# A change to a kernel

A Trainium2 kernel in raw Bass. Each change is traced through the code before it is run; then its result is given, and at the end why.

## The inputs

From the reference program:

~~~python
D_MODEL = 1024
BATCH = 1
SEQ = 512
DEPTH = 2
N_MIXERS = 2
D_FF = 2816
EPS = 1e-6
A_HEADS = 4
A_DK = 128
A_DV = 256
A_QK = A_HEADS * A_DK
A_V = A_HEADS * A_DV
A_CONV = 4
A_CHUNK = 64
A_PROJ = 2 * A_QK + 2 * A_V + 2 * A_HEADS
B_HEADS = 4
B_DH = 128
B_DV = 2 * B_DH
B_QK = B_HEADS * 2 * B_DH
B_V = B_HEADS * B_DV
B_PROJ = 2 * B_QK + B_V
ROPE_THETA = 500000.0
ROPE_DIM = B_DH // 4
Q_BLOCK = 128
N_A = (DEPTH + 1) // 2
N_B = DEPTH // 2
kernel_name = "hybrid_mlstm_diffattn_macaron_adaln"
_drawn_inputs = setup_inputs
def setup_inputs(seed: int = 0) -> dict:
    key = jax.random.key(seed)
    ks = jax.random.split(key, 24)
    f32 = jnp.float32
    def nrm(k, shape, scale):
        return jax.random.normal(k, shape, f32) * scale
    x = nrm(ks[0], (BATCH, SEQ, D_MODEL), 1.0)
    c = nrm(ks[1], (BATCH, D_MODEL), 1.0)
    offs = jax.random.randint(ks[2], (BATCH, 1), 0, 1024, dtype=jnp.int32)
    positions = (offs + jnp.arange(SEQ, dtype=jnp.int32)[None, :]).astype(jnp.int32)
    ada_w = nrm(ks[3], (DEPTH, D_MODEL, 9 * D_MODEL), 0.3 * D_MODEL ** -0.5)
    ada_base = jnp.zeros((DEPTH, 3, 3, D_MODEL), f32).at[:, :, 2, :].set(1.0)
    ada_b = (ada_base + nrm(ks[4], (DEPTH, 3, 3, D_MODEL), 0.02)).reshape(DEPTH, 9 * D_MODEL)
    norm_g = 1.0 + nrm(ks[5], (DEPTH, 3, D_MODEL), 0.02)
    ffn_w13 = nrm(ks[6], (DEPTH, 2, D_MODEL, 2 * D_FF), D_MODEL ** -0.5)
    ffn_w2 = nrm(ks[7], (DEPTH, 2, D_FF, D_MODEL), D_FF ** -0.5)
    a_w_in = nrm(ks[8], (N_A, D_MODEL, A_PROJ), D_MODEL ** -0.5)
    a_conv_w = nrm(ks[9], (N_A, A_CONV, 2 * A_QK), A_CONV ** -0.5)
    a_conv_b = nrm(ks[10], (N_A, 2 * A_QK), 0.02)
    i_bias = nrm(ks[11], (N_A, A_HEADS), 0.1)
    f_bias = jnp.linspace(3.0, 6.0, A_HEADS, dtype=f32)[None, :] + nrm(ks[12], (N_A, A_HEADS), 0.1)
    a_b_if = jnp.concatenate([i_bias, f_bias], axis=-1)
    a_norm_g = 1.0 + nrm(ks[13], (N_A, A_V), 0.02)
    a_w_out = nrm(ks[14], (N_A, A_V, D_MODEL), A_V ** -0.5)
    b_w_in = nrm(ks[15], (N_B, D_MODEL, B_PROJ), D_MODEL ** -0.5)
    b_lam = nrm(ks[16], (N_B, 4, B_DH), 0.1)
    b_norm_g = 1.0 + nrm(ks[17], (N_B, B_DV), 0.02)
    b_w_out = nrm(ks[18], (N_B, B_V, D_MODEL), B_V ** -0.5)
    final_g = 1.0 + nrm(ks[19], (D_MODEL,), 0.02)
    return {"x": x, "c": c, "positions": positions, "ada_w": ada_w, "ada_b": ada_b,
            "norm_g": norm_g, "ffn_w13": ffn_w13, "ffn_w2": ffn_w2,
            "a_w_in": a_w_in, "a_conv_w": a_conv_w, "a_conv_b": a_conv_b, "a_b_if": a_b_if,
            "a_norm_g": a_norm_g, "a_w_out": a_w_out,
            "b_w_in": b_w_in, "b_lam": b_lam, "b_norm_g": b_norm_g, "b_w_out": b_w_out,
            "final_g": final_g}
def setup_inputs(seed=0):
    import zlib
    import numpy as np
    out = dict(_drawn_inputs(seed))
    spreads = {}
    factors = {'a_conv_b': 8.0, 'a_norm_g': 12.773, 'b_norm_g': 23.937, 'final_g': 7.907}
    for name, (base, spread) in spreads.items():
        noise = np.random.default_rng([zlib.crc32(name.encode()), seed]).standard_normal(out[name].shape)
        drawn = base * np.exp(spread * noise) if base else spread * noise
        out[name] = __import__('jax').numpy.asarray(drawn.astype(out[name].dtype))
    for name, factor in factors.items():
        out[name] = (out[name] * factor).astype(out[name].dtype)
    return out
~~~

## The kernel

This version passes the check below. Parts that the changes do not touch are left out, as marked.

~~~python
import math
from contextlib import ExitStack
import numpy as np
import concourse.bass as bass
from concourse import mybir
F32 = mybir.dt.float32
F32R = mybir.dt.float32r
I32 = mybir.dt.int32
ALU = mybir.AluOpType
ACT = mybir.ActivationFunctionType
AX = mybir.AxisListType
P = 128
D = 1024
S = 512
FF = 2816
KT = D // P
FT = FF // P
# ... lines 18 to 24 left out
SUBS = 3 * LAYERS
ROPE_DIM = DK // 4
# ... lines 27 to 30 left out
SLOTS = 4
RAWS = 2
W2_SPLIT = (6, 6, 5, 5)
W2_START = (0, 6, 12, 17)
N13 = 2 * FT
NW2 = 4 * KT
UNITS_FFN = N13 + NW2
UNITS_A = 8 + 1 + 8 + 8 + 8
UNITS_B = 16 + 8 + 8
U_F0 = 0
U_A = U_F0 + UNITS_FFN
U_F1 = U_A + UNITS_A
U_F2 = U_F1 + UNITS_FFN
U_B = U_F2 + UNITS_FFN
U_F3 = U_B + UNITS_B
U_FFN = (U_F0, U_F1, U_F2, U_F3)
# ... lines 47 to 56 left out
T_FFN = (T_F0, T_F1, T_F2, T_F3)
# ... lines 58 to 67 left out
SQUARES = (KT + 1, KT + 4, KT + 1, KT + 1, KT + 4, KT + 1)
SQ_BASE = tuple(sum(SQUARES[:r]) for r in range(SUBS))
ADD_BASE = tuple(SQ_BASE[r] + r for r in range(SUBS))
Q_F0 = 0
Q_A = Q_F0 + 2 * KT
# ... lines 73 to 75 left out
Q_B = Q_F2 + 2 * KT
Q_B_OUT = Q_B + 2 * KT
Q_F3 = Q_B_OUT + KT
Q_RESULT = Q_F3 + 2 * KT
Q_IN = (Q_F0, Q_A, Q_F1, Q_F2, Q_B, Q_F3, Q_RESULT)
# ... lines 81 to 83 left out
LATE_FFN = 6
# ... lines 85 to 92 stand in the diff
                  ("conv_w", TAPS * 8), ("conv_b", 8), ("a_norm_g", 8), ("b_norm_g", 2), ("lam", 4)):
# ... lines 94 to 96 left out
TWO_PI = 2.0 * math.pi
def two_pi_parts(step):
    rest, parts = step * TWO_PI, []
    for _ in range(4):
        scale = 2.0 ** (10 - math.floor(math.log2(rest)))
        part = math.floor(rest * scale) / scale
        parts.append(part)
        rest -= part
    return parts
def build_trunk(nc, xT, c_row, cols, gate_bias, rope_rows, positions, ada, w13, w2, wa, wb, out):
    ctx = ExitStack()
    with ctx:
        def sem(name):
            return ctx.enter_context(nc.semaphore(name))
        top = [(nc.sbuf_base + 63) // 64 * 64]
        def at(name, shape, dt, offset):
            return nc.alloc_sbuf_tensor_at(name, shape, dt, offset=offset)
# ... lines 114 to 120 left out
        raw = [place(f"raw{i}", [P, 1024]) for i in range(RAWS)]
        w_hi = [place(f"w_hi{i}", [P, 1024], F32R) for i in range(SLOTS)]
        w_lo = [place(f"w_lo{i}", [P, 1024], F32R) for i in range(SLOTS)]
        buf = [place(f"buf{i}", [P, S]) for i in range(2)]
        sq = place("sq", [P, S])
        sumsq = place("sumsq", [P, S])
        rstd = place("rstd", [P, S])
        ada_region = top[0]
        ada_raw = [place(f"ada_raw{i}", [P, 1024]) for i in range(2)]
        cond = place("cond", [P, D])
        region = top[0]
        g_hi = place("g_hi", [P, FT, S], F32R)
        g_lo = place("g_lo", [P, FT, S], F32R)
        region_end = top[0]
        col = place("col", [P, N_COLS])
        ada_v = place("ada_v", [P, SLICES, KT])
# ... lines 137 to 139 left out
        ones = place("ones", [P, P])
# ... lines 141 to 152 left out
        rope_row = place("rope_row", [ROPE_DIM, 2])
# ... lines 154 to 163 left out
        def carve(parts, start, end):
            made = []
            for name, shape in parts:
                made.append(at(name, shape, F32, start))
                start += int(np.prod(shape[1:])) * 4
            assert start <= end, (parts, start - end)
            return made
        early_ada, x_sq = carve(
            [("early_ada", [P, EARLY * KT, 1024]), ("x_sq", [P, KT, S])],
            region, region_end)
        a_qk, a_v, a_o, a_h, neg_m, exp_m = carve(
            [("a_qk", [P, 8, S]), ("a_v", [P, ST, 1024]), ("a_o", [P, 8, S]), ("a_h", [P, 8, S]),
             ("neg_m", [P, HEADS, S]), ("exp_m", [P, HEADS, S])], region, region_end)
        rows = at("rows", [HEADS, 8, S], F32, region + 3 * 16384)
        WT_OFF = (0, 512, 896, 1152)
        a_wt = carve([("a_wt0", [P, 1280]), ("a_wt1", [P, 1280])], ada_region, region)
        b_qk, b_v, b_o, b_at0, b_at1, b_cos, b_sin, b_rot, b_tmp = carve(
            [("b_qk", [P, 16, S]), ("b_v", [P, ST, 1024]), ("b_o", [P, 8, S]),
             ("b_at0", [P, ST, S]), ("b_at1", [P, ST, S]),
             ("b_cos", [ROPE_DIM, S]), ("b_sin", [ROPE_DIM, S]), ("b_rot", [ROPE_DIM, S]),
             ("b_tmp", [ROPE_DIM, S])], region, region_end)
        b_at = (b_at0, b_at1)
        b_p = carve([("b_p0", [P, 2, S]), ("b_p1", [P, 2, S])], ada_region, region)
        pos_i = at("pos_i", [ROPE_DIM, S], I32, ada_region + 8192)
        acc = ctx.enter_context(nc.psum_tensor("acc", [P, 4, S], F32))
        outp = ctx.enter_context(nc.psum_tensor("outp", [P, 2, S], F32))
        stat = ctx.enter_context(nc.psum_tensor("stat", [P, S], F32))
        aux = ctx.enter_context(nc.psum_tensor("aux", [P, S], F32))
        raw_loaded = [sem(f"raw_loaded{i}") for i in range(RAWS)]
        hi_ready = sem("hi_ready")
        lo_ready = sem("lo_ready")
        unit_done = sem("unit_done")
        half_done = sem("half_done")
        acc_free = [sem(f"acc_free{i}") for i in range(4)]
        out_free = [sem(f"out_free{i}") for i in range(2)]
        sq_done = sem("sq_done")
        sq_added = sem("sq_added")
        stat_done = sem("stat_done")
        std_ready = sem("std_ready")
# ... lines 203 to 211 left out
        early_loaded = [sem(f"early_loaded{i}") for i in range(EARLY * KT // 2)]
# ... lines 213 to 219 stand in the diff
        small_loaded = sem("small_loaded")
        pos_loaded = sem("pos_loaded")
# ... lines 222 to 250 left out
        trig_arg = sem("trig_arg")
        trig_ready = sem("trig_ready")
# ... lines 253 to 273 left out
        def tok(half):
            return slice(half * H2, (half + 1) * H2)
# ... lines 276 to 281 left out
        def _(sp):
            def load_unit(u, src, n=1024):
                base, more = u
# ... lines 285 to 340 stand in the diff
                    sp.dma_start(out[k:k + 4, :, tok(half)].rearrange("k p s -> p k s"),
                                 x[:, k:k + 4, tok(half)]).then_inc(stored, 16)
            sp.wait_ge(stored, 16 * 4)
        @block.gpsimd
        def _(pool):
# ... lines 346 to 352 left out
            pool.affine_select(out=ident[:, :], in_=ident[:, :], compare_op=ALU.not_equal, fill=1.0,
                               base=0, pattern=[[-1, P]], channel_multiplier=1).then_inc(pool_consts, 1)
            pool.affine_select(out=mask_st[:, :], in_=mask_st[:, :], compare_op=ALU.is_ge, fill=MASKED,
                               base=0, pattern=[[1, P]], channel_multiplier=-1).then_inc(pool_consts, 1)
            pool.affine_select(out=mask_ts[:, :], in_=mask_ts[:, :], compare_op=ALU.is_ge, fill=MASKED,
                               base=0, pattern=[[-1, P]], channel_multiplier=1).then_inc(pool_consts, 1)
# ... lines 359 to 391 stand in the diff
                pe.matmul(bank, a_hi, b_hi, start=start, stop=False)
                pe.matmul(bank, a_hi, b_lo, start=False, stop=False)
# ... lines 394 to 438 left out
            def v_half(U, T, first):
                for m in range(4):
# ... lines 441 to 448 left out
                    last.then_inc(unit_done, 1)
            def v_product(bank, tt, k, s):
                t, n = slice(tt * P, tt * P + P), k % 2 * 512
                return three(bank, h_hi[:, k, t], h_lo[:, k, t], w_hi[s][:, n:n + 512],
# ... lines 453 to 465 stand in the diff
                pe.matmul(rstd_bank(half), ones[:, :], rstd[:, tok(half)], start=True, stop=True)\
                  .then_inc(rstd_spread, 1)
            def ffn(p):
                U, T, W = U_FFN[p], T_FFN[p], U_FFN[p] + N13
# ... lines 470 to 698 left out
            pe.wait_ge(pool_consts, 6)
# ... lines 700 to 707 stand in the diff
            ffn(1)
            ffn(2)
# ... lines 710 to 712 left out
        def _(act):
            def high_part(base, more=0, n=1024):
                act.wait_ge(raw_loaded[base % RAWS], 16 * (base // RAWS + 1) + (16 // RAWS) * more)
                if base >= SLOTS:
                    act.wait_ge(unit_done, base + more - SLOTS + 1)
                act.activation(w_hi[base % SLOTS][:, 0:n], raw[base % RAWS][:, 0:n], ACT.Copy)\
                   .then_inc(hi_ready, 1)
            def split_high(q, k, t=slice(0, S), bias=None):
# ... lines 721 to 723 left out
                else:
                    ins = act.activation(h_hi[:, k, t], buf[k % 2][:, t], ACT.Identity,
# ... lines 726 to 744 stand in the diff
                        high_part(U + k // 2)
                if n:
                    root(n, 1)
                for k in range(KT):
                    split_high(Q_IN[n] + KT + k, k, tok(1), ada_v[:, 3 * n, :])
# ... lines 750 to 754 left out
                def step(i, more):
                    for j in range(2):
                        u, f = U + 4 * i + 2 * j, 2 * i + j
                        F = FT * p + f
                        act.wait_ge(unit_done, u + 1 + 4 * more)
                        if F >= 2:
                            act.wait_ge(g_lo_ready, F - 1 + 2 * more)
                        act.activation(buf[j][:, :], acc[:, 2 * j, :], ACT.Silu)\
                           .then_inc(acc_free[2 * j], 1)
                        high_part(u + 4, 4 * more)
                        act.wait_ge(acc_free[2 * j + 1], T[2 * j + 1] + i + 1 + more)
                        dst = g_hi[:, f, :] if isinstance(more, int) else \
                            g_hi[:, bass.ds(2 * more + f, 1), :].rearrange("p a s -> p (a s)")
                        act.activation(dst, buf[j][:, :], ACT.Copy).then_inc(g_hi_ready, 1)
                        high_part(u + 5, 4 * more)
# ... lines 770 to 897 left out
            def v_evac(U, dst, half):
# ... lines 899 to 901 left out
                for tt in range(2):
                    act.activation(dst[:, tt, half * 512:half * 512 + 512], acc[:, tt, :], ACT.Copy)\
                       .then_inc(acc_free[tt], 1)
            def mixer_b():
                U, T = U_B, T_B
                def keep_qk(t, bank):
                    act.activation(b_qk[:, QK_TILE[t], :], acc[:, bank, :], ACT.Copy,
                                   scale=DK ** -0.5 if QK_TILE[t] < 8 else 1.0).then_inc(acc_free[bank], 1)
                for t in range(4):
                    high_part(U + t + 4)
                    act.wait_ge(unit_done, U + t + 1)
                    keep_qk(t, t)
                act.wait_ge(trig_arg, 2)
                act.activation(b_cos[:, :], b_cos[:, :], ACT.Sin).then_inc(trig_ready, 1)
                act.activation(b_sin[:, :], b_sin[:, :], ACT.Sin).then_inc(trig_ready, 1)
                v_evac(U + 4, b_v, 0)
                def keep_chunk(c):
                    if c < 12:
# ... lines 920 to 1015 left out
        def _(dve):
            chain = [0]
            def link(ins):
                chain[0] += 1
                ins.then_inc(dve_step, 1)
# ... lines 1021 to 1027 stand in the diff
                    if bias is None:
                        ins = dve.tensor_tensor(h_lo[:, k, t], buf[k % 2][:, t], hi, ALU.subtract)
                    else:
                        ins = dve.scalar_tensor_tensor(out=h_lo[:, k, t], in0=buf[k % 2][:, t],
# ... lines 1032 to 1034 left out
                for k in range(KT + 1):
                    if k < KT:
                        if k >= 2:
                            dve.wait_ge(act_lo_ready, q + k - 1)
# ... lines 1039 to 1044 stand in the diff
                link(dve.reciprocal(inv_col[:, two], std_col[:, two]))
                dve.tensor_tensor(rstd[:, tok(half)].rearrange("p (j k) -> p j k", k=P),
# ... lines 1047 to 1053 stand in the diff
                   .then_inc(scale_ready, 1)
                def modulated(k, half):
                    if half == 0 and k in between:
                        between[k]()
                    if k == 0:
                        dve.wait_ge(rstd_spread, 2 * n + half + 1)
                    dve.scalar_tensor_tensor(out=buf[k % 2][:, tok(half)], in0=x[:, k, tok(half)],
                                             scalar=scale_col[:, k:k + 1], in1=rstd_bank(half),
                                             op0=ALU.mult, op1=ALU.mult).then_inc(src_ready, 1)
                for half in range(2):
# ... lines 1064 to 1082 stand in the diff
            def ada_tile(src, t, done):
                dve.tensor_tensor_reduce(out=src, in0=src, in1=cond[:, :], scale=1.0, scalar=0.0,
                                         op0=ALU.mult, op1=ALU.add, accum_out=ada_sum[:, t:t + 1])\
                   .then_inc(done, 1)
            def ada_bias(sl, more=0):
                if isinstance(more, int):
                    dst, b = ada_v[:, sl, :], colv("ada_b", sl * KT, KT)
                else:
# ... lines 1091 to 1112 stand in the diff
                           .then_inc(acc_free[2 * j + 1], 1)
# ... lines 1114 to 1116 left out
                        else:
                            lo, hi = (g[:, bass.ds(2 * more + f, 1), :].rearrange("p a s -> p (a s)")
# ... lines 1119 to 1143 stand in the diff
                    dve.wait_ge(unit_done, W + 4 * KT)
                    residual(r, KT, KT - 1, outp[:, 0, tok(1)], out_free[0], tok(1))
                return {LATE_FFN: second_half}
            def out_projection(U, r):
# ... lines 1148 to 1154 stand in the diff
                def second_half(o):
                    dve.wait_ge(unit_done, U + o + 1)
                    bank, free = (outp, out_free) if o < 6 else (acc, acc_free)
# ... lines 1158 to 1167 stand in the diff
                    dve.wait_ge(unit_done, U + t + 1)
# ... lines 1169 to 1173 left out
                    for back in range(1, TAPS):
                        ins = dve.scalar_tensor_tensor(out=y[:, back:S], in0=p[:, 0:S - back],
                                                       scalar=tap[3 - back], in1=y[:, back:S],
                                                       op0=ALU.mult, op1=ALU.add)
# ... lines 1178 to 1183 stand in the diff
                dve.tensor_scalar(R[0], aux[0:HEADS, :], gbias[:, 0:1], None, ALU.add).then_inc(dve_step, 1)
# ... lines 1185 to 1188 left out
                dve.tensor_scalar(R[4], R[2], 0.0, None, ALU.min).then_inc(dve_step, 1)
# ... lines 1190 to 1195 stand in the diff
                link(dve.tensor_tensor_scan(R[1], rows_one[:, :], R[7], 0.0, ALU.mult, ALU.add))
# ... lines 1197 to 1199 left out
                dve.tensor_tensor(R[5], R[1], R[3], ALU.add).then_inc(m_rows_ready, 1)
# ... lines 1201 to 1250 left out
                link(dve.tensor_scalar(ag_col[:, :], colv("a_norm_g", 0, 8), 0.5, None, ALU.mult))
# ... lines 1252 to 1274 stand in the diff
                    h = t // 2
# ... lines 1276 to 1287 left out
                    dve.scalar_tensor_tensor(out=buf[t % 2][:, :], in0=a_o[:, t, :],
                                             scalar=ag_col[:, t:t + 1], in1=exp_m[:, h, :],
                                             op0=ALU.mult, op1=ALU.mult).then_inc(src_ready, 1)
                lows(Q_A_OUT, None, make)
                return out_projection(U + 25, 1)
            def trig_tables():
                C, Sn, A, B = b_cos[:, :], b_sin[:, :], b_rot[:, :], b_tmp[:, :]
                dve.wait_ge(pos_loaded, 16)
                link(dve.tensor_copy(A, pos_i[:, :]))
                link(dve.tensor_scalar(A, A, rope_row[:, 0:1], None, ALU.mult))
                rounder = 1.5 * 2.0 ** 23
                for step in (2.0 ** 20, 2.0 ** 10, 1.0):
                    link(dve.tensor_scalar(B, A, 1.0 / (step * TWO_PI), rounder, ALU.mult, ALU.add))
                    link(dve.tensor_scalar(B, B, rounder, None, ALU.subtract))
                    for part in two_pi_parts(step):
                        link(dve.scalar_tensor_tensor(out=A, in0=B, scalar=-part, in1=A,
                                                      op0=ALU.mult, op1=ALU.add))
                link(dve.tensor_scalar(A, A, math.pi * (1 - 2.0 ** -22), -math.pi * (1 - 2.0 ** -22),
                                       ALU.min, ALU.max))
                dve.tensor_scalar(Sn, A, rope_row[:, 1:2], None, ALU.mult).then_inc(trig_arg, 1)
                link(dve.scalar_tensor_tensor(out=B, in0=A, scalar=-1.0, in1=A, op0=ALU.mult, op1=ALU.min))
                dve.tensor_scalar(C, B, math.pi / 2, None, ALU.add).then_inc(trig_arg, 1)
            def mixer_b():
                U, T = U_B, T_B
                trig_tables()
                dve.wait_ge(trig_ready, 2)
                dve.tensor_scalar(bg_col[:, :], colv("b_norm_g", 0, 2), 1.0 - LAM_INIT, None, ALU.mult)\
                   .then_inc(dve_step, 1)
                chain[0] += 1
# ... lines 1317 to 1326 left out
                def maxima(n):
                    h, i = divmod(n, ST)
                    dve.wait_ge(s_done, 2 * n + 2)
                    diag = acc[:, 2:4, i * P:(i + 1) * P]
                    link(dve.tensor_tensor(diag, diag, mask_ts[:, :].unsqueeze(1).broadcast_to([P, 2, P]), ALU.add))
                    link(dve.tensor_reduce(row_max[:, n % 2, :], acc[:, 2:4, 0:(i + 1) * P], AX.X, ALU.max))
                    dve.tensor_scalar(neg_max[:, n % 2, :], row_max[:, n % 2, :], -1.0, None, ALU.mult)\
                       .then_inc(max_ready, 1)
                def combine(n):
                    h, i = divmod(n, ST)
                    N = (i + 1) * P
                    inv, pr = row_inv[:, n % 2, :], b_p[n % 2]
                    for c in range(2):
                        read_out(dve, T, 4 * (2 + n) + 2 + c)
                    link(dve.reciprocal(inv, row_sum[:, n % 2, :]))
                    link(dve.tensor_tensor(inv[:, 1:2], inv[:, 1:2], neg_lam[:, :], ALU.mult))
                    link(dve.tensor_scalar(pr[:, 1, 0:N], pr[:, 1, 0:N], inv[:, 1:2], None, ALU.mult))
                    dve.scalar_tensor_tensor(out=pr[:, 0, 0:N], in0=pr[:, 0, 0:N], scalar=inv[:, 0:1],
                                             in1=pr[:, 1, 0:N], op0=ALU.mult, op1=ALU.add).then_inc(p_ready, 1)
# ... lines 1346 to 1355 left out
                def inverse(h):
# ... lines 1357 to 1359 left out
                    dve.tensor_tensor(b_qk[:, 8 + 2 * h, :].rearrange("p (j k) -> p j k", k=P),
                                      ident[:, :].unsqueeze(1).broadcast_to([P, ST, P]),
# ... lines 1362 to 1384 stand in the diff
# ... lines 1385 to 1409 left out
            for sl in range(EARLY):
                for k in range(KT):
# ... lines 1412 to 1414 left out
                    if k == 0 and sl:
                        dve.wait_ge(ada_ready, sl)
                    ada_tile(early_ada[:, n, :], k, early_used)
                    if n == EARLY * KT - 3:
                        dve.wait_ge(pool_consts, 6)
# ... lines 1420 to 1432 stand in the diff
                inverse_rms(SUBS, half)
                dve.wait_ge(rstd_spread, 2 * SUBS + half + 1)
                for k in range(KT):
                    dve.scalar_tensor_tensor(out=x[:, k, tok(half)], in0=x[:, k, tok(half)],
                                             scalar=colv("final_g", k), in1=rstd_bank(half),
                                             op0=ALU.mult, op1=ALU.mult).then_inc(src_ready, 1)
# ... lines 1439 to 1485 left out
~~~

## The check

Each version is built for the chip and then run in the instruction-level simulator with its race detector on. The run must end, and the outputs must be finite and agree with the reference within bounds. A version can fail by a data race, a semaphore race, a deadlock, NaN or inf, wrong values, a read of memory that it has not written, or a refusal by the build. The simulator fills memory that was never written with NaN and refuses most reads of bytes that still belong to an earlier tile.

## Change 1, to the kernel above

~~~diff
--- before.py
+++ after.py
@@ -85,8 +85,8 @@
 LATE_MIXER = (0,1,3,5)
 SLICES = 9 * LAYERS
 EARLY = 2
-ADA_F0 = 8
-ADA_F1 = SLICES - EARLY - ADA_F0
+ADA_FIRST = (3, 8, 13)
+ADA_LOOP = 5
 COLS = {}
 _n = 0
 for _name, _w in (("ada_b", SLICES * KT), ("norm_g", SUBS * KT), ("final_g", KT),
@@ -213,7 +213,6 @@
         ada_loaded = [sem(f"ada_loaded{i}") for i in range(2)]
         ada_used = sem("ada_used")
         early_used = sem("early_used")
-        x_sq_added = sem("x_sq_added")
         ada_ready = sem("ada_ready")
         c_loaded = sem("c_loaded")
         col_loaded = sem("col_loaded")
@@ -285,56 +284,70 @@
                 if base >= RAWS:
                     sp.wait_ge(lo_ready, base + more - RAWS + 1)
                 sp.dma_start(raw[base % RAWS][:, 0:n], src).then_inc(raw_loaded[base % RAWS], 16)
-            def load_ada(sl, first, more=0):
-                for k in range(first, first + 4):
-                    a = (sl - EARLY) * KT + k
-                    if a >= 2:
-                        sp.wait_ge(ada_used, a + more * KT - 1)
-                    sp.dma_start(ada_raw[k % 2][:, :], ada[EARLY * KT + a + more * KT])\
-                      .then_inc(ada_loaded[k % 2], 16)
-            def ffn(p, ada_first, ada_steps):
+            def load_ada(sl, k, more=0):
+                a = (sl - EARLY) * KT + k
+                if a >= 2:
+                    sp.wait_ge(ada_used, a + more * KT - 1)
+                sp.dma_start(ada_raw[k % 2][:, :], ada[EARLY * KT + a + more * KT])\
+                  .then_inc(ada_loaded[k % 2], 16)
+            def load13(p, n, more=0):
+                load_unit((U_FFN[p] + n, 4 * more), w13[p * N13 + n + 4 * more])
+            def ffn(p, first=0):
                 U = U_FFN[p]
-                last = FT // 2 - 1
-                def load13(n, more=0):
-                    load_unit((U + n, 4 * more), w13[p * N13 + n + 4 * more])
-                def load2(m, o):
+                def load2(m, o, more=0):
                     n, k0 = W2_SPLIT[m] * P, W2_START[m] * P
-                    load_unit((U + N13 + m, 4 * o), w2[p * KT + o][:, k0:k0 + n], n)
-                def step(i, more, with_ada):
-                    for j in range(2):
-                        load13(4 * i + 4 + 2 * j, more)
-                        load13(4 * i + 5 + 2 * j, more)
-                        if with_ada:
-                            load_ada(ada_first + i, 4 * j, more)
-                for n in range(4):
-                    load13(n)
-                if ada_steps:
-                    step(0, 0, True)
-                    with sp.Fori(0, ada_steps - 1) as i:
-                        step(1, i, True)
-                with sp.Fori(0, last - ada_steps) as i:
-                    step(ada_steps, i, False)
-                with sp.Fori(0, KT) as o:
+                    load_unit((U + N13 + 4 * o + m, 4 * more), w2[p * KT + o + more][:, k0:k0 + n], n)
+                def step(i, more, tiles=(), slices=0):
+                    each = len(tiles) // 4
+                    for n in range(4):
+                        load13(p, 4 * i + 4 + n, more)
+                        for sl, k in tiles[n * each:(n + 1) * each]:
+                            load_ada(sl, k, slices)
+                for n in range(first, 4):
+                    load13(p, n)
+                step(0, 0, [(EARLY, k) for k in range(KT)] if p == 0 else ())
+                if p < 3:
+                    sl = ADA_FIRST[p]
+                    with sp.Fori(0, ADA_LOOP - 1) as i:
+                        step(1, 2 * i, [(sl, k) for k in range(4)], i)
+                        step(2, 2 * i, [(sl, k) for k in range(4, KT)], i)
+                    i = ADA_LOOP - 1
+                    step(1 + 2 * i, 0, [(sl + i, k) for k in range(4)])
+                    before_w2 = [(sl + i, k) for k in range(4, KT)]
+                else:
+                    with sp.Fori(0, ADA_LOOP - 1) as i:
+                        step(1, 2 * i)
+                        step(2, 2 * i)
+                    step(2 * ADA_LOOP - 1, 0)
+                    before_w2 = ()
+                for m in range(4):
+                    load2(m, 0)
+                    for sl, k in before_w2[m:m + 1]:
+                        load_ada(sl, k)
+                with sp.Fori(0, KT - 1) as o:
                     for m in range(4):
-                        load2(m, o)
+                        load2(m, 1, o)
             for c in range(EARLY * KT // 2):
+                if c == KT // 2:
+                    load13(0, 0)
+                    load13(0, 1)
                 sp.dma_start(early_ada[:, 2 * c:2 * c + 2, :],
                              ada[2 * c:2 * c + 2].rearrange("u p n -> p u n")).then_inc(early_loaded[c], 16)
-            ffn(0, EARLY, ADA_F0)
+            ffn(0, 2)
             with sp.Fori(0, (UNITS_A - 1) // 4) as i:
                 for k in range(4):
                     load_unit((U_A + k, 4 * i), wa[4 * i + k])
             load_unit((U_A + UNITS_A - 1, 0), wa[UNITS_A - 1])
             sp.wait_ge(av_done, HEADS)
             sp.dma_start(cond[:, :], c_row.broadcast_to([P, D])).then_inc(c_loaded, 16)
-            ffn(1, EARLY + ADA_F0, ADA_F1)
-            ffn(2, 0, 0)
+            ffn(1)
+            ffn(2)
             sp.wait_ge(ada_ready, SLICES)
             sp.dma_start(pos_i[:, :], positions.broadcast_to([ROPE_DIM, S])).then_inc(pos_loaded, 16)
             with sp.Fori(0, UNITS_B // 4) as i:
                 for k in range(4):
                     load_unit((U_B + k, 4 * i), wb[4 * i + k])
-            ffn(3, 0, 0)
+            ffn(3)
             for half in range(2):
                 for k in (0, 4):
                     sp.wait_ge(src_ready, Q_IN[SUBS] + 8 * half + k + 4)
@@ -359,33 +372,6 @@
             pool.affine_select(out=select[:, :, :], in_=select[:, :, :], compare_op=ALU.not_equal, fill=1.0,
                                base=0, pattern=[[-1, HEADS], [0, P]], channel_multiplier=1)\
                 .then_inc(pool_consts, 1)
-            def low_part(base, more, n=1024):
-                pool.wait_ge(hi_ready, base + more + 1)
-                s = base % SLOTS
-                pool.tensor_tensor(w_lo[s][:, 0:n], raw[base % RAWS][:, 0:n],
-                                   w_hi[s][:, 0:n].bitcast(F32), ALU.subtract).then_inc(lo_ready, 1)
-            def group_loop(U, n):
-                with pool.Fori(0, n) as i:
-                    for k in range(4):
-                        low_part(U + k, 4 * i)
-            def ffn(p):
-                group_loop(U_FFN[p], N13 // 4)
-                with pool.Fori(0, KT) as o:
-                    for m in range(4):
-                        low_part(U_FFN[p] + N13 + m, 4 * o, W2_SPLIT[m] * P)
-            pool.wait_ge(sq_done, 2)
-            pool.tensor_tensor(sumsq[:, :], x_sq[:, 0, :], x_sq[:, 1, :], ALU.add).then_inc(x_sq_added, 1)
-            for k in range(2, KT):
-                pool.wait_ge(sq_done, k + 1)
-                pool.wait_ge(x_sq_added, k - 1)
-                pool.tensor_tensor(sumsq[:, :], sumsq[:, :], x_sq[:, k, :], ALU.add).then_inc(x_sq_added, 1)
-            ffn(0)
-            group_loop(U_A, (UNITS_A - 1) // 4)
-            low_part(U_A + UNITS_A - 1, 0)
-            ffn(1)
-            ffn(2)
-            group_loop(U_B, UNITS_B // 4)
-            ffn(3)
         @block.tensor
         def _(pe):
             def three(bank, a_hi, a_lo, b_hi, b_lo, start, stop):
@@ -453,13 +439,17 @@
                              w_lo[s][:, n:n + 512], k == 0, k == KT - 1)
             def norm_sum(n, half):
                 r = n - 1
-                if r >= 0:
-                    pe.wait_ge(sq_added, ADD_BASE[r] + 1 + (KT if half == 0 else SQUARES[r]))
-                else:
-                    pe.wait_ge(x_sq_added, KT - 1)
+                pe.wait_ge(sq_added, ADD_BASE[r] + 1 + (KT if half == 0 else SQUARES[r]))
                 for j in (2 * half, 2 * half + 1):
                     last = pe.matmul(stat[:, j:j + 1], sumsq[:, j * P:(j + 1) * P], ones[:, 0:1],
                                      start=True, stop=True)
+                last.then_inc(stat_done, 1)
+            def first_norm_sum(half):
+                pe.wait_ge(sq_done, KT)
+                for j in (2 * half, 2 * half + 1):
+                    for k in range(KT):
+                        last = pe.matmul(stat[:, j:j + 1], x_sq[:, k, j * P:(j + 1) * P], ones[:, 0:1],
+                                         start=k == 0, stop=k == KT - 1)
                 last.then_inc(stat_done, 1)
             def spread_rstd(n, half):
                 pe.wait_ge(rstd_ready, 2 * n + half + 1)
@@ -700,8 +690,8 @@
             pe.wait_ge(lam_mul_ready, 1)
             pe.matmul(aux[:, 0:2], ones[:, :], lam_mul[:, :], start=True, stop=True).then_inc(lam_sum_done, 1)
             pe.wait_ge(lam_exp_ready, 1)
-            norm_sum(0, 0)
-            norm_sum(0, 1)
+            first_norm_sum(0)
+            first_norm_sum(1)
             spread_rstd(0, 0)
             ffn(0)
             mixer_a()
@@ -726,19 +716,23 @@
                                          bias=bias[:, k:k + 1])
                 ins.then_inc(act_hi_ready, 1)
             def root(n, half):
-                act.wait_ge(stat_done, 2 * n + half + 1 if n else 2)
+                act.wait_ge(stat_done, 2 * n + half + 1)
                 act.activation(std_col[:, 2 * half:2 * half + 2], stat[:, 2 * half:2 * half + 2], ACT.Sqrt,
                                bias=eps[:, 0:1], scale=1.0 / D).then_inc(std_ready, 1)
             def norm(n, U, between):
+                if n == 0:
+                    high_part(U)
+                    high_part(U + 1)
                 root(n, 0)
                 if n == 0:
                     root(n, 1)
-                high_part(U)
+                else:
+                    high_part(U)
                 act.wait_ge(ada_ready, 3 * n + 1)
                 for k in range(KT):
                     if k in between:
                         between[k]()
-                    if k == 0:
+                    if k == 0 and n:
                         high_part(U + 1)
                     split_high(Q_IN[n] + k, k, tok(0), ada_v[:, 3 * n, :])
                     if k in (4, 6):
@@ -1021,7 +1015,12 @@
                 dve.wait_ge(dve_step, chain[0])
             def colv(name, k, n=1):
                 return col[:, COLS[name] + k:COLS[name] + k + n]
-            def lows(q, bias, make, t=slice(0, S)):
+            def low_part(base, more=0, n=1024):
+                dve.wait_ge(hi_ready, base + more + 1)
+                s = base % SLOTS
+                dve.tensor_tensor(w_lo[s][:, 0:n], raw[base % RAWS][:, 0:n],
+                                  w_hi[s][:, 0:n].bitcast(F32), ALU.subtract).then_inc(lo_ready, 1)
+            def lows(q, bias, make, t=slice(0, S), units=None):
                 def low(k):
                     dve.wait_ge(act_hi_ready, q + k + 1)
                     hi = h_hi[:, k, t].bitcast(F32)
@@ -1039,6 +1038,8 @@
                         make(k)
                     if k >= 1:
                         low(k - 1)
+                        if units and k - 1 in units:
+                            low_part(units[k - 1])
             def inverse_rms(n, half):
                 two = slice(2 * half, 2 * half + 2)
                 dve.wait_ge(std_ready, 2 * n + half + 1)
@@ -1047,7 +1048,7 @@
                                   ident[:, :].unsqueeze(1).broadcast_to([P, 2, P]),
                                   inv_col[:, two].unsqueeze(2).broadcast_to([P, 2, P]), ALU.mult)\
                    .then_inc(rstd_ready, 1)
-            def norm(n, between):
+            def norm(n, U, between):
                 dve.wait_ge(ada_ready, 3 * n + 2)
                 dve.scalar_tensor_tensor(out=scale_col[:, :], in0=ada_v[:, 3 * n + 1, :], scalar=1.0,
                                          in1=colv("norm_g", n * KT, KT), op0=ALU.add, op1=ALU.mult)\
@@ -1064,19 +1065,24 @@
                     if n or half:
                         inverse_rms(n, half)
                     if half == 0:
+                        if n:
+                            low_part(U)
                         dve.wait_ge(scale_ready, n + 1)
-                    lows(Q_IN[n] + KT * half, ada_v[:, 3 * n, :], lambda k: modulated(k, half), tok(half))
+                    units = None if half else {4: U + 2, 6: U + 3} if n == 0 else {0: U + 1, 4: U + 2, 6: U + 3}
+                    lows(Q_IN[n] + KT * half, ada_v[:, 3 * n, :], lambda k: modulated(k, half), tok(half), units)
             def prepare_residual(r, factor):
                 dve.wait_ge(ada_ready, 3 * r + 3)
                 dve.tensor_scalar(gate_col[:, :], ada_v[:, 3 * r + 2, :], factor, None, ALU.mult)\
                    .then_inc(gate_ready, 1)
                 dve.memset(sumsq[:, :], 0.0).then_inc(sq_added, 1)
                 dve.wait_ge(gate_ready, r + 1)
-            def residual(r, i, o, bank, free, t=slice(0, S), more=0, dyn=None):
+            def residual(r, i, o, bank, free, t=slice(0, S), more=0, dyn=None, unit=None):
                 xs = x[:, o, t] if dyn is None else x[:, bass.ds(dyn, 1), :].rearrange("p a s -> p (a s)")
                 g = gate_col[:, o:o + 1] if dyn is None else gate_col[:, bass.ds(dyn, 1)]
                 dve.scalar_tensor_tensor(out=xs, in0=bank, scalar=g, in1=xs, op0=ALU.mult, op1=ALU.add)\
                    .then_inc(free, 1)
+                if unit is not None:
+                    low_part(*unit)
                 dve.wait_ge(sq_done, KT + SQ_BASE[r] + i + 1 + more)
                 dve.wait_ge(sq_added, ADD_BASE[r] + i + 1 + more)
                 dve.tensor_tensor(sumsq[:, t], sumsq[:, t], sq[:, t], ALU.add).then_inc(sq_added, 1)
@@ -1091,22 +1097,25 @@
                     dst = ada_v[:, bass.ds(more + sl, 1), :].rearrange("p a s -> p (a s)")
                     b = col[:, bass.ds(8 * more + COLS["ada_b"] + sl * KT, KT)]
                 dve.tensor_tensor(dst, ada_sum[:, :], b, ALU.add).then_inc(ada_ready, 1)
-            def ada_half(sl, first, more=0):
-                for k in range(first, first + 4):
-                    a = (sl - EARLY) * KT + k
-                    dve.wait_ge(ada_loaded[k % 2], 16 * (a // 2 + 1) + 64 * more)
-                    if k == 0:
-                        dve.wait_ge(ada_ready, sl + more)
-                    ada_tile(ada_raw[k % 2][:, :], k, ada_used)
-                if first:
+            def ada_one(sl, k, more=0):
+                a = (sl - EARLY) * KT + k
+                dve.wait_ge(ada_loaded[k % 2], 16 * (a // 2 + 1) + 64 * more)
+                if k == 0:
+                    dve.wait_ge(ada_ready, sl + more)
+                ada_tile(ada_raw[k % 2][:, :], k, ada_used)
+                if k == KT - 1:
                     dve.wait_ge(ada_used, (sl - EARLY + 1) * KT + 8 * more)
                     ada_bias(sl, more)
-            def ffn(p, ada_first, ada_steps):
+            def ffn(p):
                 U, T, r = U_FFN[p], T_FFN[p], N_FFN[p]
-                def step(i, more, with_ada):
+                def step(i, more, tiles=(), slices=0):
+                    each = len(tiles) // 4
                     for j in range(2):
                         u, f = U + 4 * i + 2 * j, 2 * i + j
                         F = FT * p + f
+                        low_part(u + 4, 4 * more)
+                        for sl, k in tiles[2 * j * each:(2 * j + 1) * each]:
+                            ada_one(sl, k, slices)
                         dve.wait_ge(unit_done, u + 2 + 4 * more)
                         dve.wait_ge(acc_free[2 * j], T[2 * j] + i + 1 + more)
                         dve.tensor_tensor(buf[j][:, :], buf[j][:, :], acc[:, 2 * j + 1, :], ALU.mult)\
@@ -1119,25 +1128,34 @@
                                       for g in (g_lo, g_hi))
                         dve.tensor_tensor(lo, buf[j][:, :], hi.bitcast(F32), ALU.subtract)\
                            .then_inc(g_lo_ready, 1)
-                        if with_ada:
-                            ada_half(ada_first + i, 4 * j, more)
-                if ada_steps:
+                        low_part(u + 5, 4 * more)
+                        for sl, k in tiles[(2 * j + 1) * each:(2 * j + 2) * each]:
+                            ada_one(sl, k, slices)
+                if p < 3:
                     dve.wait_ge(cond_ready, 1 if p == 0 else 2)
-                step(0, 0, ada_steps > 0)
-                if ada_steps:
-                    with dve.Fori(0, ada_steps - 1) as i:
-                        step(1, i, True)
-                done = max(ada_steps, 1)
-                with dve.Fori(0, FT // 2 - done) as i:
-                    step(done, i, False)
+                step(0, 0, [(EARLY, k) for k in range(KT)] if p == 0 else ())
+                with dve.Fori(0, ADA_LOOP) as i:
+                    if p < 3:
+                        sl = ADA_FIRST[p]
+                        step(1, 2 * i, [(sl, k) for k in range(4)], i)
+                        step(2, 2 * i, [(sl, k) for k in range(4, KT)], i)
+                    else:
+                        step(1, 2 * i)
+                        step(2, 2 * i)
                 prepare_residual(r, 0.5)
                 W = U + N13
+                n2 = [w * P for w in W2_SPLIT]
                 with dve.Fori(0, KT // 2 - 1) as i:
                     for j in range(2):
+                        for m in range(3):
+                            low_part(W + 4 * (j + 1) + m, 8 * i, n2[m])
                         dve.wait_ge(unit_done, W + 4 * j + 4 + 8 * i)
-                        residual(r, j, j, outp[:, j, :], out_free[j], more=2 * i, dyn=2 * i + j)
+                        residual(r, j, j, outp[:, j, :], out_free[j], more=2 * i, dyn=2 * i + j,
+                                 unit=(W + 4 * (j + 1) + 3, 8 * i, n2[3]))
+                for m in range(3):
+                    low_part(W + 4 * (KT - 1) + m, 0, n2[m])
                 dve.wait_ge(unit_done, W + 4 * (KT - 1))
-                residual(r, KT - 2, KT - 2, outp[:, 0, :], out_free[0])
+                residual(r, KT - 2, KT - 2, outp[:, 0, :], out_free[0], unit=(W + 4 * (KT - 1) + 3, 0, n2[3]))
                 dve.wait_ge(half_done, HALVES[r] + 1)
                 residual(r, KT - 1, KT - 1, outp[:, 1, tok(0)], out_free[1], tok(0))
                 def second_half():
@@ -1148,7 +1166,7 @@
                 prepare_residual(r, 1.0)
                 for o in range(4):
                     dve.wait_ge(unit_done, U + o + 1)
-                    residual(r, o, o, acc[:, o % 4, :], acc_free[o % 4])
+                    residual(r, o, o, acc[:, o % 4, :], acc_free[o % 4], unit=(U + o + 4,))
                 for o in range(4, KT):
                     dve.wait_ge(half_done, HALVES[r] + o - 4 + 1)
                     residual(r, o, o, acc[:, o % 4, tok(0)], acc_free[o % 4], tok(0))
@@ -1158,10 +1176,13 @@
                     residual(r, o + 4, o, bank[:, o % 4, tok(1)], free[o % 4], tok(1))
                 return {k: lambda o=o: second_half(o) for k, o in zip(LATE_MIXER, range(4, KT))}
             def v_evac(U, dst, half):
+                for m in range(3):
+                    low_part(U + m + 4)
                 dve.wait_ge(unit_done, U + 4)
                 for tt in range(2, 4):
                     dve.tensor_copy(dst[:, tt, half * 512:half * 512 + 512], acc[:, tt, :])\
                        .then_inc(acc_free[tt], 1)
+                low_part(U + 7)
             def mixer_a():
                 U, T = U_A, T_A
                 for t in range(8):
@@ -1178,6 +1199,7 @@
                         if back < TAPS - 1:
                             link(ins)
                     ins.then_inc(acc_free[t % 4], 1)
+                    low_part(U + t + 4)
                 dve.wait_ge(unit_done, U + 9)
                 dve.wait_ge(small_loaded, 32)
                 R = [rows[:, n, :] for n in range(8)]
@@ -1190,6 +1212,7 @@
                 chain[0] += 1
                 dve.scalar_tensor_tensor(out=R[3], in0=R[2], scalar=-1.0, in1=R[2],
                                          op0=ALU.mult, op1=ALU.min).then_inc(f_arg_ready, 1)
+                low_part(U + 12)
                 dve.wait_ge(dve_step, chain[0])
                 dve.wait_ge(f_log_ready, 1)
                 link(dve.tensor_tensor(R[7], R[4], R[6], ALU.subtract))
@@ -1252,23 +1275,31 @@
                 diagonal(0)
                 diagonal(1)
                 weights(0)
+                low_part(U + 21)
                 diagonal(2)
                 weights(1)
+                low_part(U + 22)
                 diagonal(3)
                 heads_out(0)
                 weights(2)
+                low_part(U + 23)
                 heads_out(1)
+                low_part(U + 24)
                 weights(3)
+                low_part(U + 25)
                 gated(0)
                 gated(1)
                 pair(0)
                 pair(1)
+                low_part(U + 26)
                 heads_out(2)
                 gated(2)
                 gated(3)
                 pair(2)
+                low_part(U + 27)
                 inverse(0)
                 inverse(1)
+                low_part(U + 28)
                 gated(4)
                 gated(5)
                 def make(t):
@@ -1362,23 +1393,29 @@
                                       head_inv[:, cs].unsqueeze(2).broadcast_to([P, ST, P]), ALU.mult)\
                        .then_inc(b_inv_ready, 1)
                 for t in range(4):
+                    low_part(U + t + 4)
                     rope(t)
                 v_evac(U + 4, b_v, 0)
                 dve.wait_ge(lam_ready, 1)
                 for n in range(4 * HEADS):
+                    if n >= 1:
+                        combine(n - 1)
+                    maxima(n)
                     if n in (7, 11):
                         pair(n // 4 - 1)
                     if n < 12:
                         rope(4 + n)
-                    maxima(n)
-                    if n >= 1:
-                        combine(n - 1)
+                        low_part(U + 12 + n)
                     if n in (6, 10):
                         keep(n // 4 - 1)
                     if n in (8, 12):
                         inverse(n // 4 - 2)
+                low_part(U + 24)
                 combine(15)
+                low_part(U + 25)
                 keep(2)
+                low_part(U + 26)
+                low_part(U + 27)
                 def make(t):
                     h = t // 2
                     if t == 1:
@@ -1420,13 +1457,16 @@
                         inverse_rms(0, 0)
                 dve.wait_ge(early_used, (sl + 1) * KT)
                 ada_bias(sl)
-            norm(0, {})
-            norm(1, ffn(0, EARLY, ADA_F0))
-            norm(2, mixer_a())
-            norm(3, ffn(1, EARLY + ADA_F0, ADA_F1))
-            norm(4, ffn(2, 0, 0))
-            norm(5, mixer_b())
-            between = ffn(3, 0, 0)
+                if sl == 0:
+                    low_part(U_F0)
+                    low_part(U_F0 + 1)
+            norm(0, U_F0, {})
+            norm(1, U_A, ffn(0))
+            norm(2, U_F1, mixer_a())
+            norm(3, U_F2, ffn(1))
+            norm(4, U_B, ffn(2))
+            norm(5, U_F3, mixer_b())
+            between = ffn(3)
             for half in range(2):
                 if half:
                     between[LATE_FFN]()
~~~

### Trace

1. Hunks in the diff's order.
   - Constants: `ADA_FIRST = (3, 8, 13)`, `ADA_LOOP = 5`.
   - `x_sq_added` removed.
   - SP: `load_ada` takes one tile; `ffn` is rebuilt; units 0 and 1 load after four early DMAs.
   - Pool: the `sumsq` sum and every `low_part` are removed.
   - PE: `first_norm_sum` sums `x_sq` straight into `stat`.
   - ACT: `root` waits `2 * n + half + 1` for n = 0 too; `norm(0)` calls `high_part` twice before `root`.
   - DVE: `low_part` added throughout, on `raw`, `w_hi`, `w_lo`, `lo_ready`; adaLN tiles re-placed; in `mixer_b`, `combine(n - 1)` precedes `maxima(n)` and `rope` follows.

2. Do the adaLN slices add up? Slices 0 and 1 are early. `ffn(0)` does slice 2 in step 0, then 3..7. `ffn(1)` does 8..12 and `ffn(2)` does 13..17, which makes 18 in all. Residual 2 wants `ada_ready` 9 and has 13 by `prepare_residual`. `norm(4)` wants 14 and has 18. `ada_loaded` rises 4·16 = 64 per slice on each semaphore, matching `+ 64 * more`. For slice 3, k = 0, a = 8, the wait is 16·5 = 80: four tiles from slice 2 plus this one. This closes.

3. SP against DVE in the FFN loop. SP runs step 0, steps 1..8 in the loop (i = 0..3) and step 9, loading units 4..43; `load2(m, 0)` then loads 44..47. DVE runs step 0 and steps 1..10, with low parts 4..47. In step 10, `low_part(u + 4)` takes unit 44, followed by tile k = 4. SP issues `load2(0, 0)` and then tile k = 4. The orders agree, and so do the last slice's indices (`sl + i` with i = 4).

4. Step 10 uses n = 1024 on W2 units loaded with 768 or 640 columns. Is the tail unwritten? `raw[0]` and `raw[1]` were filled to 1024 by earlier w13 units, and ACT's `high_part(u + 4, 4 * more)` also writes 1024 columns of `w_hi`. The tail is stale but written. Closed.

5. Is `lo_ready` in unit order now that DVE increments it?
   - Start: units 0 and 1 after slice 0, then 2 and 3 at k = 4 and 6.
   - W2: the loop takes W+4..W+27 (i = 0..2, j = 0, 1), and the tail takes W+28..W+31.
   - Mixer A: `norm` 0..3, the eight QK tiles 4..11, then 12. Two `v_evac` calls at U+9 and U+13 would give 13..20; those calls are in lines left out. Then 21..28, and `out_projection(U + 25, 1)` gives 29..32, the last of 33.
   - Mixer B: `norm` 0..3, then 4..7, `v_evac` 8..11, the n loop 12..23, then 24..27. The output projection's `U + o + 4` would give 28..31; its call is left out.
   
   The printed counts tile every unit once.

6. Is `w_lo[s]` overwritten while PE reads it? `low_part` waits `hi_ready` for unit b, and ACT made that increment only after `unit_done` ≥ b − 3, which is the last use of the slot. `raw` is reloaded only after `lo_ready`, which itself follows the high part. Both buffers are ordered.

7. Deadlock in an FFN step? DVE's first wait is `hi_ready` for u+4. ACT reaches that after `unit_done` u+1 and `g_lo_ready` F−1, both from earlier work. ACT's high part for u+5 waits `acc_free[2j+1]`, which DVE increments in its multiply before it calls `low_part(u + 5)`. There is no cycle. In the residual loop, unit W+4(j+1)+m for m = 0..2 needs `unit_done` only up to W+4j+3, which precedes the wait for W+4j+4. The fourth low part comes after the bank is freed.

8. Start-up: DVE waits for unit 0's high part after slice 0. ACT now does it before `root(0, 0)`, so it does not need DVE's `inverse_rms(0, 0)` in slice 1. ACT's earlier lines are left out, so its lambda work cannot be placed. SP loads units 0 and 1 without a wait. No printed cycle exists.

9. Mixer B order: `combine(n - 1)` works on `b_p[(n-1) % 2]` and `maxima(n)` on `acc[:, 2:4]`. Their buffers differ, and combining the earlier index first adds no dependence on a later one. `rope(4 + n)` still precedes head 1 at n = 4, since ropes 4..7 run at n = 0..3. The PE and ACT schedules are left out; nothing printed breaks.

10. `first_norm_sum`: PE waits `sq_done` ≥ KT = 8, so all squares are written. For each column j, k = 0 starts and k = 7 stops, and the column groups run one after another. By the Trainium skill's PSUM page, a start clears bits over the bank and not data, so finished columns survive. `x_sq` and `ones` are both F32. The values are right.

11. Who else touches `stat` then? `stat` is [P, 512] F32, 2048 bytes, exactly one bank.
    - PE issues `first_norm_sum(0)`: 16 matmuls to columns 0 and 1, the last one incrementing `stat_done` to 1.
    - PE issues `first_norm_sum(1)` directly after it. Its only wait is `sq_done` ≥ 8, already met. It writes columns 2 and 3 with 16 more matmuls and then makes `stat_done` 2.
    - ACT's `root(0, 0)` now waits `2 * 0 + 0 + 1` = 1 and reads `stat[:, 0:2]`.
    
    After value 1, PE's second 16 writes and ACT's read are unordered, in one bank and on all four quadrants. The removed form `if n else 2` waited for both sums.

12. Can the two `high_part` calls before `root` order them? They wait for `raw_loaded` only, since base is below SLOTS. They may delay ACT but carry nothing from PE's second half. On PE, no wait on `std_ready` stands between `first_norm_sum(0)` and `first_norm_sum(1)`. Nothing closes the pair.

13. Do disjoint columns excuse it? The Trainium skill's "PSUM — Partial Sum Buffer" says TensorE writing and ScalarE reading the same bank and quadrant at once is a collision even at disjoint columns, with wrong data possible for the reader.

14. Does the same pair occur for n ≥ 1? `norm_sum(n, 1)` waits for all of `SQUARES[r]`. DVE makes those last additions inside `between`, called after `inverse_rms(n, 0)`, which waited `std_ready`. That follows `root(n, 0)`'s read, so later norms are ordered. The kernel also splits halves across banks: `outp[:, 1, tok(0)]` is read for one half and `outp[:, 0, tok(1)]` for the other. Only n = 0 has lost its order.

15. Weighing: unit counts, adaLN counts and slot reuse close on the printed lines. The remaining fault is the `stat` bank in the first norm, where ACT reads columns 0:2 with no order against PE's writes to columns 2:4. It is met before the first FFN. Actual overlap depends on how late ACT arrives, but the missing order holds on every schedule. The forecast is a data race of the PSUM bank kind; the doubt is whether timing hides it.

Verdict before the run: it fails with a data race (chance of passing: 24 in 100).

### Result

The version failed with a data race.

~~~text
PsumBankConflict: PSUM bank conflict (core 0): Activation READ(stat) and the earlier PE WRITE(stat) both use PSUM bank 6, partitions 0-31, and nothing orders them: the earlier instruction is PE instruction #26 and engine Activation is only synchronized with PE instructions through #17.
Prior Instruction I-1252 :  PE Matmult out=[dt.float32@stat_set+3:[[512, 128], [1, 1]]] in=[dt.float32@ones_77_set:[[128, 128], [1, 1]], dt.float32@x_sq_101_set+384:[[4096, 128], [1, 128]]] start_tensor_calc=True stop_tensor_calc=False tile_size=(128, 128) tile_position=(0, 0) 
Current Instruction I-6879 : ACT Activation wait:S[stat_done]>=1 out=[dt.float32@std_col_83_set:[[4, 128], [1, 2]]] in=[dt.float32@stat_set:[[512, 128], [1, 2]], dt.float32@eps_82_set:[[1, 128], [1, 1]], 0.0009765625, 0] func=ActivationFunctionType.Sqrt  update:S[std_ready]++1
~~~

## Trying a fix

Step 11 found this fault. Activation's READ(stat) is `root(0, 0)`, whose printed wait is `stat_done` >= 1; PE's WRITE(stat) at `stat_set+3`, a start matmul on `x_sq`, belongs to `first_norm_sum(1)`. The repair must make n = 0 wait for both sums, so `root` gets `if n else 2` back.

~~~diff
--- before.py
+++ after.py
@@ -717,5 +717,5 @@
                 ins.then_inc(act_hi_ready, 1)
             def root(n, half):
-                act.wait_ge(stat_done, 2 * n + half + 1)
+                act.wait_ge(stat_done, 2 * n + half + 1 if n else 2)
                 act.activation(std_col[:, 2 * half:2 * half + 2], stat[:, 2 * half:2 * half + 2], ACT.Sqrt,
                                bias=eps[:, 0:1], scale=1.0 / D).then_inc(std_ready, 1)
~~~

With `stat_done` >= 2, both roots of the first norm follow all 32 matmuls into bank 6, while later norms keep their waits. PE needs nothing from ACT between the two sums, so the wait adds no cycle. No count or space changes. The risk is a second fault that the early stop hid: the reordered mixers, the moved low parts and left-out ACT or PE lines have not run yet. Chance of passing: 83 in 100.

The patched version deadlocked.

~~~text
DeadlockException: Deadlock detected!
simulate(): machine quiescent with 11 timeline(s) still parked — deadlock:
  Core 0: DVE waits for ACT, ACT waits for SP, SP waits for DVE.
  The program has branches, so an instruction said to be still to come may never run.
  Core 0: DVE is stuck at I-10375 (TensorScalarPtr, kernel.py:1345): trig_ready (Sem172) is 0 and must be >= 2. ACT I-8008 (Activation, kernel.py:909) would add 1, but comes 7 instructions after I-7998, where ACT is stuck; 1 more instruction would add to it.
  Core 0: ACT is stuck at I-7998 (EventSemaphore, just before kernel.py:708): raw_loaded1 (Sem101) is 2128 and must be >= 2144. SP I-991 (DMACopy, kernel.py:286) adds 16 on each pass of its loop, and SP is stuck in that loop at I-11401; 15 more instructions would add to it.
[cut]
~~~

### A second try, on top of the first

The first cause stands: the `stat` conflict is gone and a deadlock behind it shows, also of this change. `raw_loaded1` at 2128 is 133 loads; 2144 is the 134th, unit 267. With U_B = 76 + 33 + 76 + 76 = 261, that is ACT's `high_part(U + 6)`, ahead of the Sin that raises `trig_ready`. SP loads unit 267 only at `lo_ready` 266, which counts the low part of U+4. The change gave that low part to DVE, in the rope loop behind `dve.wait_ge(trig_ready, 2)`. So DVE waits for ACT, ACT for SP and SP for DVE; Pool used to make it independently. ACT's high parts U+4 to U+7 precede its Sin, so all four low parts can move between `trig_tables()` and the wait, which keeps `trig_arg` independent of them. The message's remainder is cut.

~~~diff
--- before.py
+++ after.py
@@ -1342,4 +1342,6 @@
                 U, T = U_B, T_B
                 trig_tables()
+                for t in range(4):
+                    low_part(U + t + 4)
                 dve.wait_ge(trig_ready, 2)
                 dve.tensor_scalar(bg_col[:, :], colv("b_norm_g", 0, 2), 1.0 - LAM_INIT, None, ALU.mult)\
@@ -1394,5 +1396,4 @@
                        .then_inc(b_inv_ready, 1)
                 for t in range(4):
-                    low_part(U + t + 4)
                     rope(t)
                 v_evac(U + 4, b_v, 0)
~~~

The low parts of U+4 and U+5 release the loads of U+6 and U+7, so ACT reaches its Sin and DVE its `trig_ready`. Unit order and the `lo_ready` count stay the same, and no buffer is added. Each moved low part waits only for a high part that ACT makes before the Sin. The risk lies later in mixer B, where `combine`, `maxima` and low parts U+12 to U+27 meet left-out ACT and PE schedules. Chance of passing: 80 in 100.

The patched version passed the check.

The passing run confirms both repairs together, though not on a chip. The patch cures both faults: `root(0, 0)` follows both sums, and DVE's low parts no longer stand behind the Sin they feed. It gives up ACT's start after the first sum and the interleaving of U+4 to U+7 with the ropes. Moving U+4 and U+5 would break the printed cycle; whether U+6 and U+7 had to move was not run alone. The first try says that the repair "must" make n = 0 wait for both sums, which is too strong: a wait of PE for `std_ready` between the two sums would also order the pair. That form was not run.

## Why change 1 failed

Two rules decide the case. By the Trainium skill's PSUM page, two engines' accesses to one bank and quadrant must be kept apart, whatever the columns; `if n else 2` did that before the change. A chip can be harmed: by the same page, an overlap of this kind raises `PSUM_COLLISION` and may give the reader wrong data. Actual overlap here is not run.

Second, work must not stand, on its own engine, behind a wait that can be satisfied only after that work is done, through however many engines the path runs. Here the low part releases SP's load, the load releases ACT's high part, and ACT's Sin behind it satisfies DVE's wait. Pool's separate stream kept the low parts clear of DVE's waits.

The trace in hindsight. The forecast of a data race was right for the first run. Step 11 decided it, with step 12 ruling out another order and step 13 ruling out the disjoint columns. The result settles the doubt in step 15, "whether timing hides it": the checker objected because "nothing orders them", with no proof of overlap needed. The trace missed the deadlock. Step 5 checked that mixer B's low parts come in order, step 7 looked for a cycle only in the FFN, and step 9 weighed `combine` and `maxima`; none set the low parts against DVE's wait for `trig_ready`, though those lines are printed. So step 9's "nothing printed breaks" is false: the opening of ACT's `mixer_b`, up to the two Sins, is printed and closes the cycle with SP's `load_unit`. Step 15 is wrong for the same reason to call the `stat` bank the remaining fault, since the deadlock stood behind it. Step 14's finding for n ≥ 1 agrees with the patched version, which keeps `2 * n + half + 1` there. Steps 5, 8 and 9 rested partly on left-out lines. The patched version keeps the order of `combine` and `maxima` and all the other low parts, and it passed, so those doubts are settled in the simulator.

To carry over. When a wait is lowered so that a reader starts after the first of two column groups, check whether the writer's next group goes to the same PSUM bank and quadrants without waiting for that read; disjoint columns do not separate them. When work moves from one engine's stream into another's, check every wait that now stands before it for a path back to that work.
